# A change to a kernel

A Trainium2 kernel in Tile. Each change is traced through the code before it is run; then its result is given, and at the end why.

## The inputs

From the reference program:

~~~python
D_MODEL = 1024
BATCH = 1
SEQ = 2048
DEPTH = 1
GRID_W = 64
CTX_LEN = 256
N_DIR = 2
CONV_W = 4
EPS = 1e-6
D_MIX = D_MODEL
D_FF = 4 * D_MODEL
GDN_HD = 64
GDN_WIDTH = 3 * D_MODEL // 8
GDN_HEADS = GDN_WIDTH // GDN_HD
GDN_CHUNK = 64
LRU_WIDTH = D_MODEL // 4
LRU_BLOCKS = 4
LRU_BW = LRU_WIDTH // LRU_BLOCKS
LRU_C = 8.0
RWKV_WIDTH = D_MIX - GDN_WIDTH - LRU_WIDTH
RWKV_HD = 64
RWKV_HEADS = RWKV_WIDTH // RWKV_HD
RWKV_DECAY_RANK = 64
RWKV_A_RANK = 64
RWKV_G_RANK = 128
RWKV_GN_EPS = 6.4e-4
RWKV_SIZES = (RWKV_WIDTH, RWKV_WIDTH, RWKV_WIDTH, N_DIR * RWKV_DECAY_RANK, N_DIR * RWKV_A_RANK, RWKV_G_RANK)
RWKV_IN = sum(RWKV_SIZES)
IN_SIZES = (3 * GDN_WIDTH, GDN_WIDTH, N_DIR * GDN_HEADS, N_DIR * GDN_HEADS, LRU_WIDTH, LRU_WIDTH, RWKV_IN)
D_IN = sum(IN_SIZES)
kernel_name = "hybrid_gdn_rglru_rwkv7_prefix_dit"
F32 = jnp.float32
_first_inputs = setup_inputs
_narrow_inputs = setup_inputs
~~~

The reference program's inputs, by name, type and shape:

~~~text
x: float32 [1, 2048, 1024]
c: float32 [1, 1024]
ctx: float32 [1, 256, 1024]
c_ctx: float32 [1024]
ada_w: float32 [1, 1024, 6144]
ada_b: float32 [1, 6144]
norm_mix_pre: float32 [1, 1024]
norm_mix_post: float32 [1, 1024]
norm_ffn_pre: float32 [1, 1024]
norm_ffn_post: float32 [1, 1024]
w_in: float32 [1, 1024, 3608]
gdn_conv: float32 [1, 4, 1152]
gdn_a_log: float32 [1, 2, 6]
gdn_dt_bias: float32 [1, 2, 6]
gdn_norm: float32 [1, 64]
lru_conv: float32 [1, 4, 256]
lru_conv_b: float32 [1, 256]
lru_wa: float32 [1, 2, 4, 64, 64]
lru_ba: float32 [1, 2, 256]
lru_wx: float32 [1, 2, 4, 64, 64]
lru_bx: float32 [1, 2, 256]
lru_lambda: float32 [1, 2, 256]
rwkv_mu: float32 [1, 1536]
rwkv_w0: float32 [1, 2, 384]
rwkv_w_up: float32 [1, 2, 64, 384]
rwkv_a0: float32 [1, 2, 384]
rwkv_a_up: float32 [1, 2, 64, 384]
rwkv_g_up: float32 [1, 128, 384]
rwkv_k_k: float32 [1, 384]
rwkv_k_a: float32 [1, 384]
rwkv_r_k: float32 [1, 6, 64]
rwkv_gn_w: float32 [1, 384]
rwkv_gn_b: float32 [1, 384]
w_out: float32 [1, 1024, 1024]
ffn_up: float32 [1, 1024, 4096]
ffn_down: float32 [1, 4096, 1024]
~~~

## The kernel

This version passes the check below. Parts that the changes do not touch are left out, as marked.

~~~python
from contextlib import ExitStack
from itertools import chain, zip_longest
import concourse.bass as bass
import concourse.tile as tile
from concourse import mybir
F32 = mybir.dt.float32
F32R = mybir.dt.float32r
I32 = mybir.dt.int32
AF = mybir.ActivationFunctionType
ALU = mybir.AluOpType
PSUM = bass.MemoryType.PSUM
DRAM = bass.MemoryType.DRAM
ADD, SUB, MUL = ALU.add, ALU.subtract, ALU.mult
# ... lines 14 to 17 left out
T = SEQ + CTX
NP = 9
# ... lines 20 to 24 left out
GW = 384
LW = 256
RW = 384
C_Z, C_BA, C_LX, C_LG, C_RW = 1152, 1536, 1560, 1816, 2072
NCH = T // 64
# ... lines 30 to 35 stand in the diff
    "ht": ([128, KD, HPAD], F32),
    "modc": ([128, 2, KD], F32),
    "gp2": ([128, D], F32),
    "kq": ([2, 128, NCH, 2, 3, 64], F32),
    "kv": ([2, 128, NCH, 2, 192], F32),
    "zs": ([128, 3, SEQ], F32),
    "ba": ([24, T], F32),
# ... lines 43 to 57 stand in the diff
}
class K:
    def __init__(self, tc, d, es):
        self.tc, self.nc, self.d = tc, tc.nc, d
        nc = self.nc
        self.V, self.A, self.G, self.PE, self.S = nc.vector, nc.scalar, nc.gpsimd, nc.tensor, nc.sync
        self.const = es.enter_context(tc.tile_pool(name="const", bufs=1))
# ... lines 65 to 68 left out
        self.ident = c.tile([128, 128], F32, name="ident")
        self.G.memset(self.ident, 0.0)
        self.G.affine_select(self.ident, self.ident, pattern=[[-1, 128]], compare_op=ALU.not_equal,
# ... lines 72 to 85 left out
    def act(self, out, in_, f, scale=1.0, bias=None, acc=None):
        kw = {}
# ... lines 88 to 107 left out
    def tt(self, e, out, a, b, op):
        return e.tensor_tensor(out=out, in0=a, in1=b, op=op)
    def ts(self, e, out, a, s1, op0, s2=None, op1=None):
# ... lines 111 to 113 left out
    def stt(self, out, a, s, b, op0, op1):
        return self.V.scalar_tensor_tensor(out=out, in0=a, scalar=s, in1=b, op0=op0, op1=op1)
    def rms(self, pool, ss, n, eps):
        V = self.V
# ... lines 118 to 124 left out
        for _ in range(4):
# ... lines 126 to 128 left out
    def mm(self, out, l, r, start=True, stop=True):
        self.last = self.PE.matmul(out, l, r, start=start, stop=stop).ins
    def params(self):
        d, S, tc = self.d, self.S, self.tc
# ... lines 133 to 137 left out
        with tc.tile_pool(name="par", bufs=1) as p, tc.tile_pool(name="parp", bufs=2, space=PSUM) as pp:
            for nm, rows in (("A", rowsA), ("B", rowsB)):
# ... lines 140 to 144 left out
                for k, r in rows:
                    src = d[k]
# ... lines 147 to 160 left out
def ada_first(k, pp, tag):
# ... lines 162 to 170 left out
    with k.tc.tile_pool(name="adaw", bufs=4, reuse_waits="tile") as p:
# ... lines 172 to 192 left out
ADA_W = 128
def ada_part(k, j, q, w):
    c0 = j * D + ADA_W * q
    src = k.d["ada_w"][0, :, c0:c0 + ADA_W].rearrange("(k p) f -> p k f", p=128)
    for a in range(2):
        k.G.dma_start(out=w[a], in_=src[:, 4 * a:4 * a + 4, :])
# ... lines 199 to 208 left out
    k.S.dma_start(out=out, in_=k.d["ada_b"][0:1, j * D + c0:j * D + c0 + ADA_W].to_broadcast([128, ADA_W]))
    k.S.dma_start(out=gr, in_=k.d[gain][0:1, c0:c0 + ADA_W].to_broadcast([128, ADA_W]))
# ... lines 211 to 234 left out
def make_h(k, w, pp, tag):
# ... lines 236 to 238 left out
    k.S.dma_start(out=d["ht"][:, :, 0:2], in_=zf[:, :, 0:2])
    k.S.dma_start(out=d["ht"][:, :, 258:261], in_=zf[:, :, 0:3])
    k.S.dma_start(out=d["ht"][:, :, 2309:2312], in_=zf[:, :, 0:3])
    def load(p):
        xt = []
        for i in range(2):
            t = w.tile([128, D], F32, name="mhx", bufs=2)
            src = d["ctx"][0, 128 * i:128 * i + 128, :] if p == 0 else \
                d["x"][0, 256 * (p - 1) + 128 * i:256 * (p - 1) + 128 * i + 128, :]
            k.S.dma_start(out=t, in_=src)
            xt.append(t)
        return xt
# ... lines 251 to 276 left out
    k.S.dma_start(out=raw, in_=src)
# ... lines 278 to 280 left out
class Proj:
    def __init__(self, k, es, tag, psb=2, u=4, hb=3, raw=4, side="right"):
# ... lines 283 to 315 left out
    def load(self, p):
        k = self.k
        out = []
        o = poff(p)
        for q in range(0, KD, self.u):
            raw, hh, hl = self.raw(F32), self.hp.tile([128, self.u, PW], F32R, name="hh"), self.raw(F32R)
            k.S.dma_start(out=raw, in_=k.d["ht"][:, q:q + self.u, o:o + PW])
            for a in range(0, self.u, 2):
                x = slice(a, a + 2)
                k.A.copy(hh[:, x, :], raw[:, x, :])
                k.tt(k.G, hl[:, x, :], raw[:, x, :], hh[:, x, :], SUB)
            out.append((hh, hl))
        return out
    def parts(self, f, h, a=0, b=PW):
        k = self.k
        ps = self.pp.tile([128, 512], F32, name="proj")
# ... lines 332 to 338 left out
    def products(self, ps, f, h, kk, a, b):
        hh, hl = h[kk // self.u]
        m = self.hi[f].shape[2]
        for n, (w, x) in enumerate(((self.hi[f], hh), (self.hi[f], hl), (self.lo[f], hh))):
            self.k.mm(ps[0:m, 0:b - a], w[:, kk, :], x[:, kk % self.u, a:b], kk == 0 and n == 0, kk == KD - 1 and n == 2)
    def feats(self, fs, h, a=0, b=PW):
        ps = [self.pp.tile([128, 512], F32, name="proj") for _ in fs]
        for kk in range(KD):
            for p, f in zip(ps, fs):
                self.products(p, f, h, kk, a, b)
        return ps
def drain(parts):
    while True:
# ... lines 352 to 356 left out
    k.act(out, ps, AF.Ln, scale=scale, bias=eps)
    k.act(out, out, AF.Exp, scale=-0.5)
def to_rows(k, pool, work, dst, src, tag):
    n = work.tile([128, 2, 2, 3, 64], F32, name="rows", tag=tag, bufs=1)
    for b in range(2):
        ps = pool.tile([128, 3, 2, 64], F32, name="nps", tag="sm")
        for pr in range(3):
            k.PE.transpose(ps[:, pr].rearrange("p a x -> p (a x)"), src[:, pr, 128 * b:128 * b + 128], k.ident)
        (k.A.copy if b == 0 else k.V.tensor_copy)(n[:, :, b], ps.rearrange("p r a x -> p a r x"))
# ... lines 366 to 374 stand in the diff
    c4 = lambda v: v.rearrange("p r (n t) -> p r n t", t=64)
    pj = Proj(k, es, "g", u=2, hb=5, raw=5)
    w = es.enter_context(tc.tile_pool(name="gfw", bufs=2, side="right"))
    gt = chain(gates(k), decays(k, sm))
    rest = ada_rest(k, es.enter_context(k.tc.tile_pool(name="adr", bufs=1, side="right")), sm, "sm")
    def rows(p, y, a):
        to_rows(k, sm, w, d["kv"][0, :, 4 * p:4 * p + 4, a, :], y, "gsq")
    def normed(p, y, sq, s):
        scale = 64.0 if s else 1.0
        k.table("natural_log_exp_and_others")
        for a, b in ((0, 2), (2, 3)):
            ps = sm.tile([128, 2, 256], F32, name="gssq", tag="sm")
            for j in range(a, b):
                k.mm(ps[:, j - a, :], k.ones2, sq[:, j, :])
# ... lines 389 to 391 left out
        k.tt(V, yk.rearrange("p c j t -> p j c t"), c4(y), c4(sq), MUL)
        yr = w.tile([128, 4, 3, 64], F32, name="gyr", bufs=1)
        V.tensor_copy(yr, yk[:, :, :, ::-1])
        for dd, v in enumerate((yk, yr)):
# ... lines 396 to 401 left out
    before = None
    tiles = lambda c: [(c + 128 * j, 128) for j in range(3)]
# ... lines 404 to 439 left out
        for _, p, h in pj.passes([[(C_LX + 128 * j, 128) for j in range(4)]]):
# ... lines 441 to 447 left out
def gdn_gates(k):
    N = 4
    with ExitStack() as es:
        pj = Proj(k, es, "z", psb=2)
        w = es.enter_context(k.tc.tile_pool(name="zfw", bufs=N, side="right"))
        wait = []
        for _, p, h in pj.passes([[(C_Z + 128 * j, 128) for j in range(3)]]):
            for j in range(3 if p else 0):
                ps = yield from pj.parts(j, h, 2, 258)
                x = w.tile([128, 256], F32, name="z")
                k.A.copy(x, ps[:, 0:256])
                wait.append((x, p, j))
                if len(wait) == N - 1 or p == NP - 1 and j == 2:
                    k.table("sigmoid_and_others")
                if k.tables == "sigmoid_and_others":
                    for x, p_, j_ in wait:
                        z = w.tile([128, 256], F32, name="zt", bufs=1)
                        k.act(z, x, AF.Tanh, scale=0.5)
                        k.stt(z, z, 1.0, x, ADD, MUL)
# ... lines 467 to 469 left out
def turns(*parts):
    for _ in zip_longest(*parts):
        yield
def rwkv_out(k, w, pp, tag):
    d, tc, V, A, G, pc = k.d, k.tc, k.V, k.A, k.G, k.pc
    for p in PIECES:
        t = slice(256 * p, 256 * p + 256)
# ... lines 477 to 484 stand in the diff
            ps = pp.tile([128, 2, 256], F32, name="rops", tag=tag)
            for j in range(a, b):
                k.mm(ps[:, j - a, :], k.ones2, y[:, :, j, :])
            for j in range(a, b):
                k.stt(c4(o)[:, j], c4(ps)[:, j - a], -1.0 / 64, y[:, :, j, :], MUL, ADD)
# ... lines 490 to 492 left out
        for a, b in ((0, 2), (2, 3)):
            ps = pp.tile([128, 2, 256], F32, name="rops", tag=tag)
            for j in range(a, b):
                k.mm(ps[:, j - a, :], k.ones2, o2[:, j, :])
# ... lines 497 to 500 left out
        k.S.dma_start(out=o, in_=d["bv"][:, :, t])
        k.tt(G, o2, o2, o, ADD)
        k.tt(G, o2, o2, rg, MUL)
        k.S.dma_start(out=d["ro"][:, :, t], in_=o2)
        yield
def gates(k):
    d, tc, V, A, G = k.d, k.tc, k.V, k.A, k.G
    es = ExitStack()
    p = es.enter_context(tc.tile_pool(name="gt", bufs=1, side="right"))
    def col(name, dd):
        t = p.tile([54, 1], F32, name=f"{name}{dd}")
        k.S.dma_start(out=t, in_=d[name][0, dd, :].rearrange("(h o) -> h o", o=1).unsqueeze(1).to_broadcast([6, 9, 1]))
# ... lines 513 to 518 left out
        k.S.dma_start(out=d["gb"][a, dd].rearrange("h (n t) -> (h n) t", t=256), in_=x)
    msk = p.tile([54, 16, 16], F32, name="msk")
    G.memset(msk, 1.0)
    for dd in range(2):
        b = p.tile([54, 256], F32, name="b", tag=("gsps", "c")[dd])
        k.S.dma_start(out=b, in_=d["ba"][6 * dd:6 * dd + 6, :].rearrange("h (n t) -> (h n) t", t=256))
# ... lines 525 to 528 left out
    for dd in range(2):
# ... lines 530 to 533 left out
        k.S.dma_start(out=x, in_=d["ba"][12 + 6 * dd:18 + 6 * dd, :].rearrange("h (n t) -> (h n) t", t=256))
# ... lines 535 to 555 left out
        pre = p.tile([54, 4, 4], F32, name="pre")
# ... lines 557 to 575 left out
def decays(k, pp):
    d, V, G = k.d, k.V, k.G
    es = ExitStack()
    w = es.enter_context(k.tc.tile_pool(name="gd", bufs=1, side="right"))
    neg = w.tile([128, 64], F32, name="neg")
    rows = w.tile([64, 4, 2, 64], F32, name="rows")
    G.memset(neg, 0.0)
    for h in HALF:
        G.affine_select(neg[h], neg[h], pattern=[[1, 64]], compare_op=ALU.is_ge, fill=-1e30, base=0, channel_multiplier=-1)
    G.memset(rows, 0.0)
    gb = d["gb"][0:3].rearrange("a d h t -> (a d h) t")
    for p in range(NP):
        for par in range(2):
            o = 32 * (1 - par)
            src = gb[par::2, 256 * p:256 * p + 256].rearrange("x (c t) -> x c t", t=64)
            for q in range(2):
                k.S.dma_start(out=rows[o:o + 18, :, q, :], in_=src)
        ps = pp.tile([128, 4, 64], F32, name="gdps", tag="sm")
# ... lines 594 to 596 left out
        for par in range(2):
            V.tensor_copy(cols[HALF[par]], ps[HALF[par], :, 32 * par:32 * par + 18])
        k.S.dma_start(out=d["gc"][:, 4 * p:4 * p + 4], in_=cols)
        yield
        for dd in range(2):
            dm = w.tile([128, 3, 4, 64], F32, name="dm")
            for par in range(2):
                src = d["gb"][0, dd, par::2, 256 * p:256 * p + 256].rearrange("h (c t) -> h c t", t=64)
# ... lines 605 to 617 left out
RW_TILES = [9, 10, 11, 3, 4, 5, 6, 7, 8, 0, 1, 2]
def rwkv_sweep(k, pj, pss, beside):
    d, tc, V, A, G = k.d, k.tc, k.V, k.A, k.G
    pc = k.pc
    with ExitStack() as es:
        c1 = es.enter_context(tc.tile_pool(name="rc", bufs=1, reuse_waits="tile"))
        w = es.enter_context(tc.tile_pool(name="rw", bufs=1, reuse_waits="tile"))
        psn = es.enter_context(tc.tile_pool(name="rsn", bufs=2, space=PSUM))
# ... lines 626 to 644 left out
        for nm in ("rwkv_w_up", "rwkv_a_up", "rwkv_g_up"):
            up = c1.tile([128, RW], F32, name=nm)
            src = d[nm][0]
# ... lines 648 to 651 left out
        c4 = lambda t: t.rearrange("p a (n t) -> p a n t", t=64)
        def lerp(h, fs, outs):
            at = [RW_TILES.index(f) for f in fs]
            tiles = pj.feats(at, h, 1, 259) if fs[-1] == RW_TILES[-1] else (drain(pj.parts(t, h, 1, 259)) for t in at)
# ... lines 656 to 660 left out
        for i, p in enumerate(RW_ORDER):
# ... lines 662 to 670 left out
            if lat:
# ... lines 672 to 674 left out
                for j in range(3):
                    ps = pss.tile([128, 512], F32, name="rps")
                    k.mm(ps[:, 0:256], gup[:, 128 * j:128 * j + 128], x3[:, 2, :])
                    A.copy(g[:, j, :], ps[:, 0:256])
                k.S.dma_start(out=d["rg"][:, :, t0 - 256:t0], in_=g)
# ... lines 680 to 683 left out
            rn = w.tile([128, 3, 256], F32, name="rn", tag="e3")
# ... lines 685 to 688 left out
            for a, b in ((0, 2), (2, 3)):
                ps = pss.tile([128, 2, 256], F32, name="rps")
                for j in range(a, b):
                    k.mm(ps[:, j - a, :], k.ones2, rn[:, j, :])
                k.act(rn[:, a:b, :], ps[:, 0:b - a, :], AF.Ln, bias=1e-6)
            k.act(rn, rn, AF.Exp, scale=-0.5)
            for _ in range(2 if i == 0 else 1):
                next(beside, None)
            for j in range(3):
# ... lines 698 to 707 stand in the diff
                c = w.tile([128, 3, 256], F32, name="c")
                e3 = w.tile([128, 3, 256], F32, name="e3")
                lw = w.tile([128, 3, 256], F32, name="lw")
                ta = w.tile([128, 3, 256], F32, name="ta")
                hs = slice(64 * dd, 64 * dd + 64)
                for up, x, b, o in ((wup, x3[:, 0, :], hw0, lw), (aup, x3[:, 1, :], ha0, ta)):
                    for j in range(3):
                        ps = pss.tile([128, 512], F32, name="rps")
                        k.mm(ps[:, 0:256], up[hs, 128 * j:128 * j + 128], x[hs, :])
                        k.act(o[:, j, :], ps[:, 0:256], AF.Tanh, scale=0.5, bias=b[:, 3 * dd + j:3 * dd + j + 1])
                k.ts(V, lw, lw, -0.5 * E05, MUL, -0.5 * E05, ADD)
                m = fl(rst)[:, dd:dd + 768]
                f = (lambda t: t[:, ::-1]) if dd else (lambda t: t)
                V.tensor_tensor_scan(out=f(fl(c)), data0=f(m), data1=f(fl(lw)), initial=0.0, op0=MUL, op1=ADD)
                k.tt(G, lw, c, lw, SUB)
# ... lines 723 to 732 stand in the diff
                kd = w.tile([128, 3, 256], F32, name=f"kd{dd}")
# ... lines 734 to 748 stand in the diff
                k.tt(G, kds[0], kds[0], r, MUL)
                bv = w.tile([128, 3, 256], F32, name="bv", tag="g")
                for j in range(3):
                    ps = pss.tile([128, 512], F32, name="rps")
                    k.mm(ps[:, 0:256], ork[:, j, :], kds[0][:, j, :])
                    k.tt(V, bv[:, j, :], ps[:, 0:256], v[:, j, :], MUL)
                k.S.dma_start(out=d["bv"][:, :, t0 - 256:t0], in_=bv)
def front(k):
    with ExitStack() as es:
        pj = Proj(k, es, "r", psb=3, u=2, hb=6, raw=6, side="left")
        pss = es.enter_context(k.tc.tile_pool(name="rss", bufs=3, space=PSUM))
        parts = make_h(k, es.enter_context(k.tc.tile_pool(name="mh", bufs=1, side="right")), pss, "rps")
        next(parts)
        ada_first(k, pss, "rps")
        for _ in range(3):
            next(parts)
        pj.weights([(C_RW + 128 * f, 128) for f in RW_TILES])
        rwkv_sweep(k, pj, pss, parts)
def softplus(k, p, x, n, m, tag):
    V = k.V
    e = p.tile([n, m], F32, name=tag + "e")
    r = p.tile([n, m], F32, name=tag + "r")
    s2 = p.tile([n, m], F32, name=tag + "s")
# ... lines 772 to 784 left out
class Lru:
# ... lines 786 to 810 left out
        k.S.dma_start(out=k.d["gg"][:, j, 256 * p - 256:256 * p], in_=u)
    def run(self, es):
        k, w = self.k, self.w
        d, tc, V, A, G, pc = k.d, k.tc, k.V, k.A, k.G, k.pc
        toks = [(0, CTX)] + [(CTX + 512 * i, 512) for i in range(4)]
        c1 = es.enter_context(tc.tile_pool(name="lc", bufs=1, side="right"))
# ... lines 817 to 843 left out
        def scans(j, xc):
            hs = self.x[j][:, 0:SEQ]
            last, seen = [0.0, 0.0], set()
            for g in (slice(0, 2), slice(2, 3), slice(3, 4), slice(4, 5)):
                both = []
                k.table("sigmoid_and_others")
                for dd in range(2):
                    i4 = 2 * dd + j
                    r, iv, th = [c1.tile([128, 768], F32, name=f"{nm}{dd}") for nm in ("lr", "li", "lth")]
                    at, q = [], 0
# ... lines 854 to 881 left out
                for m in range(g.stop - g.start):
                    for dd, (r, iv, th, at, _) in enumerate(both):
                        f = (lambda v: v[:, ::-1]) if dd else (lambda v: v)
                        o, n, _, s = at[m]
                        l = slice(o - CTX, o - CTX + n)
                        first = o > 0 and o not in seen
# ... lines 888 to 913 left out
def chunk_of(dd, n):
    b, i = divmod(n, 4)
    return 4 * piece_of(dd, b) + (i if dd == 0 else 3 - i)
class Lanes:
    def __init__(self, k, es):
        self.k = k
        self.p = es.enter_context(k.tc.tile_pool(name="ln", bufs=1, side="right"))
    def invert(self, mu, y, n, psp, upper=False):
        k = self.k
        V, G, A = k.V, k.G, k.A
        q = [slice(32 * i, 32 * i + 32) for i in range(4)]
        fst, snd = (q[0], q[2]), (q[1], q[3])
        c0, c1 = slice(0, 32), slice(32, 64)
# ... lines 927 to 950 left out
        V.transpose(out=x.rearrange("p u i -> p i u"), in_=yl)
        yield True
        for part, cc in ((slice(0, 128), c1), (fst[0], c0), (fst[1], c0)):
            V.transpose(out=y[part, :, cc].rearrange("p u i -> p i u"), in_=sw(yl[part]))
        for u0 in range(0, n, 16):
            m = min(16, n - u0)
            pc = psp.tile([128, 16, 32], F32, name="lmc", tag="lm")
            for u in range(m):
                for f, s in zip(fst, snd):
                    k.mm(pc[s, u, :], mo[f, u0 + u, :], x[f, u0 + u, :])
            yield False
            c = self.p.tile([128, 16, 32], F32, name="lc")
            for s in snd:
                A.copy(c[s, 0:m, :], pc[s, 0:m, :])
            py = psp.tile([128, 16, 32], F32, name="lmy", tag="lm")
            for u in range(m):
                for f, s in zip(fst, snd):
                    k.mm(py[f, u, :], c[s, u, :], y[s, u0 + u, c1])
            for f in fst:
                A.copy(y[f, u0:u0 + m, c1], py[f, 0:m, :])
            yield False
class Rounds:
    def __init__(self, sizes):
        self.sizes, self.at, self.ends = sizes, [], []
        for q, m in enumerate(sizes):
            self.at += [(q, u) for u in range(m)]
# ... lines 977 to 994 stand in the diff
        if inv is None or held and taken < rounds.free(begun - 3):
            return False
        held = next(inv, None)
        if held is None:
            inv, made = None, begun
        return True
# ... lines 1001 to 1017 stand in the diff
        while made < rounds.need(n):
# ... lines 1019 to 1034 stand in the diff
            if inverse():
                yield
            if next(ahead, False):
                yield
    k.step = NCH
def gdn_mixer(k, es, ln):
    rounds = Rounds([24] + 6 * [32])
    d, tc, V, A, G = k.d, k.tc, k.V, k.A, k.G
    half = HALF
    c1 = es.enter_context(tc.tile_pool(name="gc1", bufs=1, side="right"))
    colt = c1.tile([128, NCH, 18], F32, name="colt")
    k.S.dma_start(out=colt, in_=d["gc"])
    mu = c1.tile([128, 32, 64], F32, name="mu")
    ys = [c1.tile([128, 32, 64], F32, name=f"y{i}") for i in range(2)]
    ld = es.enter_context(tc.tile_pool(name="gld", bufs=2, side="right"))
    w = es.enter_context(tc.tile_pool(name="gmw", bufs=3, side="right"))
    ch = es.enter_context(tc.tile_pool(name="gch", bufs=2, side="right"))
    psg = es.enter_context(tc.tile_pool(name="gpg", bufs=1, space=PSUM, side="right"))
    psl = es.enter_context(tc.tile_pool(name="gpl", bufs=1, space=PSUM, side="right"))
    psc = es.enter_context(tc.tile_pool(name="gpc", bufs=2, space=PSUM, side="right"))
    for t in (mu, *ys):
        G.memset(t, 0.0)
    ee, late = {}, {}
    def gram(dd, n):
        c = chunk_of(dd, n)
        kq = ld.tile([128, 3, 64], F32, name="kq")
        dm = ld.tile([128, 3, 64], F32, name="dm", bufs=3)
        k.S.dma_start(out=kq, in_=d["kq"][dd, :, c, 0])
        k.S.dma_start(out=dm, in_=d["dm"][dd, :, c])
        k.tt(G, dm, dm, colt[:, c, 12 + 3 * dd:15 + 3 * dd].unsqueeze(2).to_broadcast([128, 3, 64]), MUL)
        ps = psg.tile([128, 3, 64], F32, name="gg")
# ... lines 1066 to 1072 stand in the diff
        c = chunk_of(dd, n)
        sl = c % 2
        if n % 2 == 0:
            e = w.tile([128, 3, 128], F32, name="e")
            t = 128 * (c // 2)
            for par in range(2):
                src = d["gb"][3, dd, par::2, t:t + 128].unsqueeze(0).to_broadcast([64, 3, 128])
                k.S.dma_start(out=e[half[par]], in_=src)
            ee[dd] = e
        e = ee[dd][:, :, 64 * sl:64 * sl + 64]
        kq = ld.tile([128, 2, 3, 64], F32, name="kqe", bufs=4)
        qa = ld.tile([128, 2, 3, 64], F32, name="qa", bufs=4)
        kv = ld.tile([128, 2, 3, 64], F32, name="kv", bufs=4)
        kn, vn = kv[:, 0], kv[:, 1]
        dm = ld.tile([128, 3, 64], F32, name="dml", bufs=2)
        k.S.dma_start(out=kq, in_=d["kq"][dd, :, c])
        k.S.dma_start(out=dm, in_=d["dm"][dd, :, c])
        k.S.dma_start(out=kv, in_=d["kv"][dd, :, c].rearrange("p a (r x) -> p a r x", x=64))
        ps = psc.tile([128, 3, 64], F32, name="gps")
        for r in range(3):
            for par in range(2):
                k.mm(ps[half[1 - par], r, :], kq[half[par], 0, r, :], kq[half[par], 1, r, :])
        for par in range(2):
            h, o = half[par], half[1 - par]
            k.tt(V, qa[o, par], ps[o], dm[o], MUL)
            k.tt(G, qa[h, par], kq[h, 1], e[h], MUL)
        k.tt(G, kq[:, 0], kq[:, 0], e, MUL)
        for r in range(3):
            k.act(kn[:, r, :], kn[:, r, :], AF.Copy, scale=colt[:, c, 6 + 3 * dd + r:7 + 3 * dd + r])
        late[dd, n] = (kq, qa, vn, kn, e[:, :, 63:64])
    st = []
    for dd in range(2):
# ... lines 1105 to 1107 left out
    def step(dd, n):
        kq, qa, vn, kn, el = late.pop((dd, n))
        c = chunk_of(dd, n)
        s, s2 = st[dd], ch.tile([128, 2, 3, 64], F32, name=f"s{dd}")
        st[dd] = s2
        z = psc.tile([128, 3, 64], F32, name="gps")
        for r in range(3):
            for par in range(2):
                h, o = half[par], half[1 - par]
                k.mm(z[o, r, :], kq[h, 0, r, :], s[h, par, r, :])
        r_ = ch.tile([128, 3, 64], F32, name=f"r{dd}", bufs=1)
        k.tt(V, r_, vn, z, SUB)
        se = ch.tile([128, 3, 64], F32, name=f"se{dd}", bufs=1)
        for par in range(2):
            h = half[par]
            k.tt(G, se[h], s[h, par], el[h].to_broadcast([64, 3, 64]), MUL)
        yield
        v = psc.tile([128, 3, 64], F32, name="gps")
        for r in range(3):
            for o in half:
                q, u = rounds.lane(dd, n, r)
                k.mm(v[o, r, :], ys[q % 2][o, u, :], r_[o, r, :])
        bt = colt[:, c, 12 + 3 * dd:15 + 3 * dd].unsqueeze(2).to_broadcast([128, 3, 64])
        for par in range(2):
            o = half[1 - par]
            k.tt(V, s[o, par], v[o], bt[o], MUL)
        yield
        ds = psc.tile([128, 3, 64], F32, name="gps")
        for r in range(3):
            for par in range(2):
                h, o = half[par], half[1 - par]
                k.mm(ds[h, r, :], kn[o, r, :], s[o, par, r, :])
        for par in range(2):
            h = half[par]
            k.tt(V, s2[h, par], se[h], ds[h], ADD)
        yield
        if n >= 4:
            out = psl.tile([128, 3, 64], F32, name="gout", tag="lm")
            for r in range(3):
                for par in range(2):
                    k.mm(out[half[par], r, :], s[:, par, r, :], qa[:, par, r, :])
            os = ch.tile([128, 3, 64], F32, name=f"o{dd}")
# ... lines 1150 to 1163 stand in the diff
    G.memset(msk, 1.0)
    for eq in range(2):
# ... lines 1166 to 1270 stand in the diff
    for _ in main:
        owe += k.rate
        while owe >= 1.0:
            owe -= 1.0
# ... lines 1275 to 1288 stand in the diff
            rec = Lru(k, e2)
            yield from lru_features(k, rec)
            with ExitStack() as e3:
                run = rec.run(e3)
                yield next(run)
                first = OutWeights(k, range(6))
                yield from turns(run, chain(gdn_gates(k), first.load(e1)))
        k.rate = rate
        last = OutWeights(k, range(6, KD))
        yield from last.load(e1)
        yield from out_proj(k, e1, {**first.at, **last.at})
PIECES = [3, 4, 2, 5, 1, 6, 0, 7]
class OutWeights:
    def __init__(self, k, rows):
        self.k, self.rows, self.at = k, rows, {}
    def load(self, es):
        k = self.k
        w = es.enter_context(k.tc.tile_pool(name=f"wo{self.rows[0]}", bufs=1))
        for kk in self.rows:
            hi, lo = [w.tile([128, D], F32R, name=f"o{x}{kk}") for x in ("hi", "lo")]
            for c in (slice(a, a + 256) for a in range(0, D, 256)):
                split(k, (k.V, k.G)[kk % 2], k.d["w_out"][0, 128 * kk:128 * kk + 128, c],
                      w.tile([128, 256], F32, name="oraw"), hi[:, c], lo[:, c])
            self.at[kk] = hi, lo
            yield
def out_proj(k, es, wo):
    d, tc, V, A, G = k.d, k.tc, k.V, k.A, k.G
# ... lines 1316 to 1319 left out
    k.S.dma_start(out=mc, in_=d["modc"])
    gp = w.tile([128, D], F32, name="ogp")
    k.S.dma_start(out=gp, in_=d["gp2"])
# ... lines 1323 to 1335 left out
        for dd in range(2):
            k.S.dma_start(out=go[:, dd], in_=d["go"][dd, :, t.start // 64:t.stop // 64])
        for y, src in ((z, d["zs"]), (mx[:, 3:5, :], d["lo"]), (mx[:, 5:8, :], d["ro"])):
# ... lines 1339 to 1342 left out
        ps = pp.tile([128, 3, 128], F32, name="ops")
# ... lines 1344 to 1361 left out
        k.S.dma_start(out=x, in_=d["x"][0, t, :])
# ... lines 1363 to 1390 left out
        k.S.dma_start(out=d["x1"][t, :], in_=x)
# ... lines 1392 to 1412 left out
        k.S.dma_start(out=d["h2"][:, :, tokens(i)], in_=h)
# ... lines 1414 to 1433 left out
def ffn(k):
    d, tc, V, A, G = k.d, k.tc, k.V, k.A, k.G
    NF = DFF // 128
    RB, UB, DB = 3, 4, 5
    with ExitStack() as es:
        pool = lambda name, bufs, **kw: es.enter_context(tc.tile_pool(name=name, bufs=bufs, reuse_waits="tile", side="right", **kw))
# ... lines 1440 to 1502 left out
        for hf in range(2):
            pieces = PIECES[4 * hf:4 * hf + 4]
            accs = [c2.tile([128, D], F32, name=f"facc{tt}") for tt in range(8)]
            for f2 in range(NF // 2):
                if hf == 0 and 4 <= f2 < 4 + D // ADA_W:
                    gate(f2 - 4)
                acts, downs = zip(*[up(2 * f2 + fi, h) for fi in range(2)])
                end = f2 == NF // 2 - 1
                if end and hf == 0:
                    h = tokens(PIECES[4:8])
                for tt in range(8):
                    g, c = tt // 4, slice(128 * (tt % 4), 128 * (tt % 4) + 128)
                    for oh in range(2):
                        s = slice(512 * oh, 512 * oh + 512)
                        ps = pd.tile([128, 512], F32, name="fdn")
                        n = 0
                        for fi in range(2):
                            for a, b in ((0, 0), (0, 1), (1, 0)):
                                k.mm(ps, acts[fi][a][:, g, c], downs[fi][b][:, s], n == 0, n == 5)
                                n += 1
                        if f2 == 0:
                            V.tensor_copy(accs[tt][:, s], ps)
                        else:
                            k.tt(V, accs[tt][:, s], accs[tt][:, s], ps, ADD)
                    if end:
# ... lines 1528 to 1535 stand in the diff
        "lru_wx", "lru_bx", "lru_lambda", "rwkv_mu", "rwkv_w0", "rwkv_w_up", "rwkv_a0", "rwkv_a_up", "rwkv_g_up",
        "rwkv_k_k", "rwkv_k_a", "rwkv_r_k", "rwkv_gn_w", "rwkv_gn_b", "w_out", "ffn_up", "ffn_down"]
def kernel(**inputs):
    import numpy as _np
    import concourse.bacc as _bacc
# ... lines 1541 to 1548 left out
    with tile.TileContext(nc, schedule_with_timeline_sim=True) as tc, ExitStack() as es:
        dr = es.enter_context(tc.tile_pool(name="dr", bufs=1, space=DRAM))
# ... lines 1551 to 1555 left out
~~~

## The check

Each version is built for the chip and then run in the instruction-level simulator with its race detector on. The run must end, and the outputs must be finite and agree with the reference within bounds. A version can fail by a data race, a semaphore race, a deadlock, NaN or inf, wrong values, a read of memory that it has not written, or a refusal by the build. The simulator fills memory that was never written with NaN and refuses most reads of bytes that still belong to an earlier tile. Tile gives a tile its slot at its first write; tiles of one tag take their slots in the order in which the code first writes them, while other ready work may be reordered; a deadlock over slots is found when the kernel is built.

## Change 1, to the kernel above

~~~diff
--- before.py
+++ after.py
@@ -30,6 +30,9 @@
 HALF = (slice(0, 64), slice(64, 128))
 TABLED = (AF.Exp, AF.Ln, AF.Tanh, AF.Sigmoid, AF.Silu, AF.Sqrt)
 E05 = 0.6065306597126334
+def steps_of(dd, p):
+    b = p if dd == 0 or p == 0 else NP - p
+    return slice(4 * b, 4 * b + 4)
 def poff(p):
     return 0 if p == 0 else 259 + 256 * (p - 1)
 SCRATCH = {
@@ -43,15 +46,14 @@
     "gb": ([4, 2, 6, T], F32),
     "gc": ([128, NCH, 18], F32),
     "dm": ([2, 128, NCH, 3, 64], F32),
-    "pk": ([2, 128, NCH, 3, 4, 64], F32),
-    "we": ([2, 128, 3, NCH], F32),
-    "vr": ([2, 128, NCH, 2, 192], F32),
+    "pk": ([128, NCH, 2, 3, 4, 64], F32),
+    "vr": ([128, NCH, 2, 192], F32),
     "bv": ([128, 3, SEQ], F32),
     "rg": ([128, 3, SEQ], F32),
     "gg": ([128, 2, SEQ], F32),
     "lo": ([128, 2, SEQ], F32),
     "ro": ([128, 3, SEQ], F32),
-    "yo": ([2, 128, NCH - 4, 3, 64], F32),
+    "yo": ([128, 2, NCH - 4, 3, 64], F32),
     "go": ([2, 128, NCH - 4, 3, 64], F32),
     "x1": ([SEQ, D], F32),
     "h2": ([128, KD, SEQ], F32),
@@ -366,9 +368,14 @@
     for c in range(2):
         for par in range(2):
             k.S.dma_start(out=dst[HALF[1 - par], c::2, :], in_=n[HALF[c], par].rearrange("p b r x -> p b (r x)"))
-def backwards(k, rows):
-    to, src = [rows(i).rearrange("(a t) c x -> a t (c x)", t=64) for i in (1, 0)]
-    k.S.dma_start(out=to, in_=src[:, ::-1, :])
+def backwards(k, rows, turn=False):
+    if not turn:
+        to, src = [rows(i).rearrange("(a t) c x -> a t (c x)", t=64) for i in (1, 0)]
+        k.S.dma_start(out=to, in_=src[:, ::-1, :])
+        return
+    for c in range(4):
+        to, src = [rows(i)[:, j].rearrange("(a t) x -> a t x", t=64) for i, j in ((1, 3 - c), (0, c))]
+        k.S.dma_start(out=to, in_=src[:, ::-1, :])
 def gdn_features(k, es, sm):
     d, tc, V, A, G = k.d, k.tc, k.V, k.A, k.G
     cw = k.pc["gdn_conv"]
@@ -477,8 +484,8 @@
         y, o, rg = [w.tile([128, 3, 256], F32, name=f"ro{n}") for n in range(3)]
         y0, c4 = y, lambda v: v.rearrange("p r (c t) -> p r c t", t=64)
         y, y2 = [x.rearrange("p r t -> p (r t)").rearrange("p (c r t) -> p c r t", r=3, t=64) for x in (y, o)]
-        for x, src in ((y, d["yo"][0]), (y2, d["yo"][1])):
-            k.S.dma_start(out=x, in_=src[:, 4 * p:4 * p + 4])
+        for x, src in ((y, d["yo"][:, 0, 4 * p:4 * p + 4]), (y2, d["yo"][:, 1, 28 - 4 * p:32 - 4 * p][:, ::-1])):
+            k.S.dma_start(out=x.rearrange("p c r t -> p c (r t)"), in_=src.rearrange("p c r t -> p c (r t)"))
         k.S.dma_start(out=rg, in_=d["rg"][:, :, t])
         k.tt(G, y, y, y2, ADD)
         for a, b in ((0, 2), (2, 3)):
@@ -698,10 +705,9 @@
                 k.stt(kk[:, j, :], kx[:, j, :], pc["rwkv_k_k"][:, j:j + 1], rn[:, j, :], MUL, MUL)
             three(6, v)
             three(0, r)
-            vr = d["vr"][0, :, 4 * p:4 * p + 4]
-            to_rows(k, psn, w, vr[:, :, 0, :], v, "c")
-            k.S.dma_start(out=vr[:, :, 1, :], in_=vr[:, :, 0, :])
-            backwards(k, lambda i: d["vr"][i, :, 4 * p:4 * p + 4].rearrange("p c a x -> p c (a x)"))
+            vr = lambda dd: d["vr"][:, steps_of(dd, p), dd]
+            to_rows(k, psn, w, vr(0), v, "c")
+            backwards(k, vr, True)
             kds = []
             for dd in range(2):
                 pk = w.tile([128, 4, 3, 4, 64], F32, name="pk")
@@ -723,10 +729,8 @@
                 k.act(e3, c, AF.Exp, scale=-1.0)
                 k.act(lw, lw, AF.Exp)
                 k.act(c, c, AF.Exp)
-                we = w.tile([128, 3, 4], F32, name="we", bufs=2)
-                V.tensor_copy(we, c4(c)[:, :, :, 0 if dd else 63])
-                k.S.dma_start(out=d["we"][dd, :, :, 4 * p:4 * p + 4], in_=we)
-                rv = (lambda t: t[:, :, :, ::-1]) if dd else (lambda t: t)
+                rv = (lambda t: t[:, :, ::-1, ::-1]) if dd else (lambda t: t)
+                V.tensor_copy(k.wend[:, steps_of(dd, p), dd, :].rearrange("p n r -> p r n"), rv(c4(c))[:, :, :, 63])
                 at = lambda a: pk[:, :, :, a, :].rearrange("p n r t -> p r n t")
                 k.tt(V, at(0), rv(c4(kk)), rv(c4(lw)), MUL)
                 k.tt(V, at(3), rv(c4(r)), rv(c4(c)), MUL)
@@ -734,15 +738,13 @@
                 for j in range(3):
                     k.ts(V, kd[:, j, :], ta[:, j, :], ka5[:, j:j + 1], MUL, kb5[:, j:j + 1], ADD)
                 k.tt(G, kd, kd, kx, MUL)
-                k.tt(V, at(1), rv(c4(kd)), rv(c4(e3)), MUL)
+                k.tt(V, at(2), rv(c4(kd)), rv(c4(e3)), MUL)
                 for j in range(3):
                     k.stt(e3[:, j, :], kk[:, j, :], -0.5, e3[:, j, :], MUL, MUL)
                 for j in range(3):
-                    k.stt(pk[:, :, j, 2, :], rv(c4(ta))[:, j], 1.0, rv(c4(e3))[:, j], ADD, MUL)
-                k.S.dma_start(out=d["pk"][dd, HALF[1], 4 * p:4 * p + 4], in_=pk[HALF[1]])
-                for a, to in enumerate((0, 2, 1, 3)):
-                    k.S.dma_start(out=d["pk"][dd, HALF[0], 4 * p:4 * p + 4, :, to, :].rearrange("p n r t -> p (n r) t"),
-                                  in_=pk[HALF[0], :, :, a, :].rearrange("p n r t -> p (n r) t"))
+                    k.stt(pk[:, :, j, 1, :], rv(c4(ta))[:, j], 1.0, rv(c4(e3))[:, j], ADD, MUL)
+                k.S.dma_start(out=d["pk"][:, steps_of(dd, p), dd].rearrange("p n r a t -> p n (r a t)"),
+                              in_=pk.rearrange("p n r a t -> p n (r a t)"))
                 kds.append(kd)
             if lat:
                 k.tt(G, kds[0], kds[0], kds[1], ADD)
@@ -977,18 +979,18 @@
             self.ends.append(len(self.at))
     def lane(self, dd, n, r):
         return self.at[6 * n + 3 * dd + r]
-    def runs(self, dd, n):
+    def runs(self, first, n):
         r = 0
-        while r < 3:
-            q, u = self.lane(dd, n, r)
-            m = min(3 - r, self.sizes[q] - u)
+        while r < n:
+            q, u = self.at[first + r]
+            m = min(n - r, self.sizes[q] - u)
             yield q, slice(u, u + m), slice(r, r + m), u + m == self.sizes[q]
             r += m
     def need(self, n):
         return self.lane(1, n, 2)[0] + 1
     def free(self, q):
         return -(-self.ends[q] // 6) if q >= 0 else 0
-def chains(k, rounds, gram, load, lanes, step, lead):
+def chains(k, rounds, gram, load, lanes, step, lead, early):
     inv, begun, made, held, taken = None, 0, 0, False, 0
     def inverse():
         nonlocal inv, made, held
@@ -1001,17 +1003,16 @@
     def operands():
         nonlocal inv, begun, held
         for n in range(NCH):
-            for dd in range(2):
-                while 2 * n + dd >= 2 * taken + lead:
-                    yield False
-                for q in gram(dd, n):
-                    yield True
-                    if q is not None:
-                        while inv is not None:
-                            if not inverse():
-                                yield False
-                        inv, begun, held = lanes(q, rounds.sizes[q]), begun + 1, False
-                        inverse()
+            while n >= taken + lead:
+                yield False
+            for q in gram(n):
+                yield True
+                if q is not None:
+                    while inv is not None:
+                        if not inverse():
+                            yield False
+                    inv, begun, held = lanes(q, rounds.sizes[q]), begun + 1, False
+                    inverse()
     ahead = operands()
     loaded = 0
     for n in range(NCH):
@@ -1019,16 +1020,14 @@
             a, b = next(ahead, False), inverse()
             assert a or b
             yield
-        while loaded < min(n + 2, NCH) and loaded == 0:
-            for dd in range(2):
-                load(dd, loaded)
+        while loaded < min(n + early, NCH):
+            load(loaded)
             loaded += 1
         k.step = n
-        for m, _ in enumerate(zip(*[step(dd, n) for dd in range(2)])):
+        for m, _ in enumerate(step(n)):
             yield
             if m == 1 and loaded < NCH:
-                for dd in range(2):
-                    load(dd, loaded)
+                load(loaded)
                 loaded += 1
             if m == 3:
                 taken = n + 1
@@ -1066,7 +1065,7 @@
         for r in range(3):
             for par in range(2):
                 k.mm(ps[half[1 - par], r, :], kq[half[par], r, :], kq[half[par], r, :])
-        for q, u, r, end in rounds.runs(dd, n):
+        for q, u, r, end in rounds.runs(6 * n + 3 * dd, 3):
             k.stt(mu[:, u, :], ps[:, r, :], -1.0, dm[:, r, :], MUL, MUL)
             yield q if end else None
     def load(dd, n):
@@ -1150,14 +1149,17 @@
             A.copy(os[:, :, ::-1] if dd else os, out)
             k.S.dma_start(out=d["go"][dd, :, c - 4], in_=os)
         yield
-    return chains(k, rounds, gram, load, lambda q, m: ln.invert(mu, ys[q % 2], m, psl), step, 20)
+    def both(f):
+        return lambda n: [f(dd, n) for dd in range(2)]
+    return chains(k, rounds, lambda n: chain(*both(gram)(n)), both(load), lambda q, m: ln.invert(mu, ys[q % 2], m, psl),
+                  lambda n: zip(*both(step)(n)), 10, 1)
 def rwkv_mixer(k, es, ln, psg):
-    rounds = Rounds(9 * [24])
+    rounds = Rounds([24] + 6 * [32])
     d, tc, V, A, G = k.d, k.tc, k.V, k.A, k.G
     half = HALF
     c1 = es.enter_context(tc.tile_pool(name="rc1", bufs=1))
-    ld = es.enter_context(tc.tile_pool(name="rld", bufs=16))
-    ch = es.enter_context(tc.tile_pool(name="rch", bufs=2))
+    ld = es.enter_context(tc.tile_pool(name="rld", bufs=3))
+    ch = es.enter_context(tc.tile_pool(name="rch", bufs=1))
     psl = es.enter_context(tc.tile_pool(name="rpl", bufs=1, space=PSUM))
     psc = es.enter_context(tc.tile_pool(name="rpc", bufs=2, space=PSUM))
     msk = c1.tile([128, 2, 64], F32, name="msk")
@@ -1166,105 +1168,108 @@
         for h in half:
             G.affine_select(msk[h, eq, :], msk[h, eq, :], pattern=[[1, 64]], compare_op=ALU.is_ge,
                             fill=0.0, base=eq - 1, channel_multiplier=-1)
+    mask = lambda h, eq: msk[h, eq:eq + 1, :].to_broadcast([h.stop - h.start, 6, 64])
     mu = c1.tile([128, 32, 64], F32, name="mu")
     ys = [c1.tile([128, 32, 64], F32, name=f"y{i}") for i in range(2)]
     for t in (mu, *ys):
         G.memset(t, 0.0)
-    wend = c1.tile([128, 2, 3, NCH], F32, name="wend")
-    k.S.dma_start(out=wend, in_=d["we"].rearrange("d p r c -> p d r c"))
-    pre, late = {}, {}
-    def gram(dd, n):
-        c = chunk_of(dd, n)
-        am = ld.tile([128, 2, 3, 64], F32, name="am")
-        zl = ld.tile([128, 2, 3, 64], F32, name="zl")
-        pk = ld.tile([128, 3, 4, 64], F32, name="pk", bufs=2)
-        k.S.dma_start(out=pk, in_=d["pk"][dd, :, c])
-        ges = [psg.tile([128, 3, 128], F32, name=f"rg{par}", tag="sm") for par in range(2)]
-        for r in range(3):
-            for h, ge in zip(half, ges):
-                k.mm(ge[:, r, :], pk[h, r, 1:3, :].rearrange("p a t -> p (a t)"), pk[h, r, 0:4:3, :])
-        for par, ge in enumerate(ges):
+    all_ = slice(0, 128)
+    late, states = {}, {}
+    units = [(u, par) for u in range(6) for par in range(2)]
+    def gram(n):
+        pb = ld.tile([128, 6, 2, 64], F32, name="pb")
+        k.S.dma_start(out=pb.rearrange("p u a t -> p u (a t)"),
+                      in_=d["pk"][:, n, :, :, 0:2, :].rearrange("p e r a t -> p (e r) (a t)"))
+        ps = psg.tile([128, 6, 64], F32, name="rm", tag="sm")
+        for u, par in units:
+            h = half[par]
+            k.mm(ps[h, u, :], pb[h, u, 1, :], pb[h, u, 0, :])
+        for q, at, u, end in rounds.runs(6 * n, 6):
+            A.copy(mu[:, at, :], ps[:, u, :])
+            yield q if end else None
+    def values(n):
+        sv = ld.tile([128, 4, 6, 64], F32, name="sv")
+        to, vr = sv.rearrange("p a u x -> p a (u x)"), d["vr"][:, n].rearrange("p e x -> p (e x)")
+        k.S.dma_start(out=to[half[1], 0:2], in_=vr[half[1]].unsqueeze(1).to_broadcast([64, 2, 384]))
+        k.S.dma_start(out=to[half[0], 2], in_=vr[half[0]])
+        k.S.dma_start(out=to[half[1], 3], in_=vr[half[0]])
+        states[n] = sv
+    def load(n):
+        pk = ld.tile([128, 6, 4, 64], F32, name="pk")
+        k.S.dma_start(out=pk.rearrange("p u a t -> p (u a t)"), in_=d["pk"][:, n].rearrange("p e r a t -> p (e r a t)"))
+        values(n)
+        if n == 0:
+            for par in range(2):
+                G.memset(states[0][half[par], 2 * par], 0.0)
+        zl = ld.tile([128, 2, 6, 64], F32, name="zl")
+        am = ld.tile([128, 2, 6, 64], F32, name="am")
+        ps = psg.tile([128, 6, 64], F32, name="rkp", tag="sm")
+        for u, par in units:
+            k.mm(ps[half[1 - par], u, :], pk[half[par], u, 2, :], pk[half[par], u, 0, :])
+        for par in range(2):
             h, o = half[par], half[1 - par]
             A.copy(zl[h, par], pk[h, :, 0, :])
-            k.tt(V, am[:, par], ge[:, :, 64:128], msk[:, 1:2, :].to_broadcast([128, 3, 64]), MUL)
-            k.tt(V, zl[o, par], ge[o, :, 0:64], msk[o, 0:1, :].to_broadcast([64, 3, 64]), MUL)
-        pre[dd, n] = (am, zl)
-        for q, u, r, end in rounds.runs(dd, n):
-            for h, ge in zip(half, ges):
-                A.copy(mu[h, u, :], ge[h, r, 0:64])
-            yield q if end else None
-    def values(dd, n):
-        return d["vr"][dd, :, chunk_of(dd, n)].rearrange("p a (r x) -> p a r x", x=64)
-    st = []
-    for dd in range(2):
-        s = ch.tile([128, 2, 3, 64], F32, name=f"s{dd}")
-        k.S.dma_start(out=s, in_=values(dd, 0))
+            k.tt(V, zl[o, par], ps[o], mask(o, 0), MUL)
+        ps = [psg.tile([128, 6, 64], F32, name=f"rbk{par}", tag="sm") for par in range(2)]
+        for u, par in units:
+            h = half[par]
+            k.mm(ps[par][:, u, :], pk[h, u, 1:3, :].rearrange("p a t -> p (a t)"), pk[h, u, 3, :])
         for par in range(2):
-            G.memset(s[half[par], par], 0.0)
-        st.append(s)
-    def load(dd, n):
-        c = chunk_of(dd, n)
-        uv = ld.tile([128, 2, 3, 64], F32, name="uv", bufs=3)
-        k.S.dma_start(out=uv, in_=values(dd, n))
-        kbr = ld.tile([128, 3, 3, 64], F32, name="kbr", bufs=4)
-        k.S.dma_start(out=kbr, in_=d["pk"][dd, :, c, :, 1:4, :])
-        kw, rt = kbr[:, :, 0:2, :], kbr[:, :, 2, :]
-        kbn = ld.tile([128, 3, 128], F32, name="kbn", bufs=3)
-        k.tt(G, kw, kw, wend[:, dd, :, c:c + 1].unsqueeze(3).to_broadcast([128, 3, 2, 64]), MUL)
-        tp = psc.tile([128, 3, 128], F32, name="rps")
-        for r in range(3):
-            k.PE.transpose(tp[:, r, :], kw[:, r].rearrange("p a t -> p (a t)"), k.ident)
-        A.copy(kbn, tp)
-        late[dd, n] = (*pre.pop((dd, n)), kbn, uv, rt)
-    def step(dd, n):
-        am, zl, kbn, uv, rt = late.pop((dd, n))
-        c = chunk_of(dd, n)
-        s, s2 = st[dd], ch.tile([128, 2, 3, 64], F32, name=f"s{dd}")
-        st[dd] = s2
-        if n + 1 < NCH:
-            k.S.dma_start(out=s2, in_=values(dd, n + 1))
-        z = psc.tile([128, 3, 64], F32, name="rps")
-        for r in range(3):
-            for par in range(2):
-                k.mm(z[half[par], r, :], zl[:, par, r, :], s[:, par, r, :])
-        zz = ch.tile([128, 3, 64], F32, name=f"zz{dd}", bufs=1)
+            k.tt(V, am[:, par], ps[par], mask(all_, 1), MUL)
+        kw = ld.tile([128, 6, 128], F32, name="kw", bufs=2)
+        k.tt(G, kw, pk[:, :, 1:3, :].rearrange("p u a t -> p u (a t)"),
+             k.wend[:, n].rearrange("p e r -> p (e r)").unsqueeze(2).to_broadcast([128, 6, 128]), MUL)
+        kbn = ld.tile([128, 6, 128], F32, name="kbn")
+        for dd in range(2):
+            tp = psg.tile([128, 3, 128], F32, name="rtp", tag="sm")
+            for r in range(3):
+                k.PE.transpose(tp[:, r, :], kw[:, 3 * dd + r, :], k.ident)
+            A.copy(kbn[:, 3 * dd:3 * dd + 3, :], tp)
+        late[n] = am, zl, kbn, pk
+    def step(n):
+        am, zl, kbn, pk = late.pop(n)
+        sv = states.pop(n)
+        z = psc.tile([128, 6, 64], F32, name="rps")
+        for u, par in units:
+            k.mm(z[half[par], u, :], zl[:, par, u, :], sv[:, 2 * par, u, :])
+        zz = ch.tile([128, 6, 64], F32, name="zz")
         V.tensor_copy(zz, z)
-        se = ch.tile([128, 3, 64], F32, name=f"se{dd}", bufs=1)
+        se = ch.tile([128, 6, 64], F32, name="se")
         for par in range(2):
             h = half[par]
-            k.tt(G, se[h], s[h, par], wend[h, dd, :, c:c + 1].to_broadcast([64, 3, 64]), MUL)
-        yield
-        u = psc.tile([128, 3, 64], F32, name="rps")
-        for r in range(3):
-            for h in half:
-                q, at = rounds.lane(dd, n, r)
-                k.mm(u[h, r, :], ys[q % 2][h, at, :], zz[h, r, :])
-        V.tensor_copy(uv[half[0], 0], u[half[0]])
-        A.copy(uv[half[1], 1], u[half[1]])
-        yield
-        ds = psc.tile([128, 3, 64], F32, name="rps")
-        for r in range(3):
+            k.tt(G, se[h], sv[h, 2 * par],
+                 k.wend[h, n].rearrange("p e r -> p (e r)").unsqueeze(2).to_broadcast([64, 6, 64]), MUL)
+        yield
+        us = [psc.tile([128, 6, 64], F32, name="rps") for _ in range(2)]
+        for u, par in units:
+            h = half[par]
+            q, at = rounds.at[6 * n + u]
+            k.mm(us[par][half[0], u, :], ys[q % 2][h, at, :], zz[h, u, :])
+        V.tensor_copy(sv[half[0], 1], us[0][half[0]])
+        A.copy(sv[half[0], 3], us[1][half[0]])
+        yield
+        if n + 1 < NCH:
+            ds = psc.tile([128, 6, 64], F32, name="rps")
+            for u, par in units:
+                h = half[par]
+                k.mm(ds[h, u, :], kbn[:, u, h], sv[:, 2 * par + 1, u, :])
             for par in range(2):
                 h = half[par]
-                k.mm(ds[h, r, :], kbn[:, r, h], uv[:, par, r, :])
-        for par in range(2):
-            h = half[par]
-            k.tt(V, s2[h, par], se[h], ds[h], ADD)
+                k.tt(V, states[n + 1][h, 2 * par], se[h], ds[h], ADD)
         yield
         if n >= 4:
-            out = psl.tile([128, 3, 64], F32, name="rout", tag="lm")
-            for r in range(3):
-                for par in range(2):
-                    h = half[par]
-                    k.mm(out[h, r, :], s[h, par, r, :], rt[h, r, :], r == 0, False)
-            for r in range(3):
-                for par in range(2):
-                    k.mm(out[half[par], r, :], uv[:, par, r, :], am[:, par, r, :], False, r == 2)
-            os = ch.tile([128, 3, 64], F32, name=f"o{dd}")
-            A.copy(os[:, :, ::-1] if dd else os, out)
-            k.S.dma_start(out=d["yo"][dd, :, c - 4], in_=os)
-        yield
-    return chains(k, rounds, gram, load, lambda q, m: ln.invert(mu, ys[q % 2], m, psl, True), step, 16)
+            out = psl.tile([128, 6, 64], F32, name="rout", tag="lm")
+            for u, par in units:
+                h = half[par]
+                k.mm(out[h, u, :], sv[h, 2 * par, u, :], pk[h, u, 3, :], u == 0, False)
+            for u, par in units:
+                k.mm(out[half[par], u, :], sv[:, 2 * par + 1, u, :], am[:, par, u, :], False, u == 5)
+            os = ch.tile([128, 2, 3, 64], F32, name="o", bufs=2)
+            A.copy(os[:, 0], out[:, 0:3])
+            A.copy(os[:, 1, :, ::-1], out[:, 3:6])
+            A.dma_start(out=d["yo"][:, :, n - 4].rearrange("p e r t -> p e (r t)"), in_=os.rearrange("p e r t -> p e (r t)"))
+        yield
+    return chains(k, rounds, gram, load, lambda q, m: ln.invert(mu, ys[q % 2], m, psl, True), step, 12, 2)
 def weave(k, main, side, rate):
     k.step, k.rate = -1, rate
     owe = 0.0
@@ -1275,14 +1280,13 @@
             next(side, None)
     for _ in side:
         pass
-def middle(k, rates=(0.95, 1.0, 0.7)):
-    with ExitStack() as e1:
-        ln = Lanes(k, e1)
-        with ExitStack() as es:
-            sm = es.enter_context(k.tc.tile_pool(name="msm", bufs=3, space=PSUM))
-            weave(k, rwkv_mixer(k, es, ln, sm), gdn_features(k, es, sm), rates[0])
-        with ExitStack() as es:
-            weave(k, gdn_mixer(k, es, ln), others(k, rates[2]), rates[1])
+def mixed(k, ln, rate=0.95):
+    with ExitStack() as es:
+        sm = es.enter_context(k.tc.tile_pool(name="msm", bufs=3, space=PSUM))
+        weave(k, rwkv_mixer(k, es, ln, sm), gdn_features(k, es, sm), rate)
+def rest(k, ln, rates=(1.0, 0.7)):
+    with ExitStack() as es:
+        weave(k, gdn_mixer(k, es, ln), others(k, rates[1]), rates[0])
 def others(k, rate):
     with ExitStack() as e1:
         with ExitStack() as e2:
@@ -1528,8 +1532,13 @@
                         last(hf, tt, accs[tt], pieces)
 def body(tc, d, es):
     k = K(tc, d, es)
-    front(k)
-    middle(k)
+    with ExitStack() as e2:
+        with ExitStack() as e1:
+            k.wend = e1.enter_context(tc.tile_pool(name="we", bufs=1)).tile([128, NCH, 2, 3], F32, name="wend")
+            front(k)
+            ln = Lanes(k, e2)
+            mixed(k, ln)
+        rest(k, ln)
     ffn(k)
 _INS = ["x", "c", "ctx", "c_ctx", "ada_w", "ada_b", "norm_mix_pre", "norm_mix_post", "norm_ffn_pre", "norm_ffn_post",
         "w_in", "gdn_conv", "gdn_a_log", "gdn_dt_bias", "gdn_norm", "lru_conv", "lru_conv_b", "lru_wa", "lru_ba",
~~~

### Trace

1. Hunks in order.
- `steps_of(dd, p)`: maps a piece to chunk indices in processing order.
- SCRATCH: `pk` becomes [128, NCH, 2, 3, 4, 64], `vr` [128, NCH, 2, 192], `yo` [128, 2, 32, 3, 64]; `we` is removed.
- `backwards(turn=True)`: four DRAM-to-DRAM DMAs, reversing chunk order and rows.
- `rwkv_out`: reads `yo` direction 1 with chunks reversed.
- `rwkv_sweep`: `vr` by step, `k.wend` in SBUF, `rv` reverses chunks too, `pk` slots 1 and 2 swapped, one DMA.
- `Rounds.runs(first, n)`; `chains` takes per-step callbacks and `early`.
- `gdn_mixer`: wraps with `both`, lead 10, early 1.
- `rwkv_mixer`: both directions merged into 6 units. Tags of `ld` are now `pb`, `sv`, `pk`, `zl`, `am`, `kbn` (bufs 3) and `kw` (bufs 2); PSUM tags `sm` (3), `rps` (2), `lm` (1).
- `middle` splits into `mixed` and `rest`; `body` opens pool `we` in `e1` and `Lanes` in `e2`.

2. Step indices. T = 2304, NCH = 36, NP = 9. For dd=1, p=1 gives b=8, steps 32..35, and p=8 gives steps 4..7. With `rv` reversing n, step 4+i holds chunk 35-i. `piece_of` is left out, but backward order 35, 34, ... fits `3 - i`. For p=0, steps 0..3 hold chunks 3..0. `backwards` writes `vr(1)[:, 3-c]` from `vr(0)[:, c]`, the same reversal. `wend` takes `rv(c4(c))[:, :, :, 63]`, which is original t=0 for dd=1, as before. All nine pieces and both directions fill `wend`.

3. `yo`. Step n writes index n-4 for both directions. For dd=1, latent chunk L sits at step 35-L, index 31-L. Piece p needs L = 4p..4p+3, indices 31-4p down to 28-4p. The slice `28-4p:32-4p` reversed gives exactly these: p=0 gives 31..28, p=7 gives 3..0. The `(r t)` run stays contiguous and only the DRAM-side step is negative.

4. Does the `pk` layout agree with its readers? Slots are now 0=kk, 1=b, 2=kd, 3=r on both halves. The old `mu[h]` was `ge[h, r, 0:64]`: for half 0 the stored order put b in slot 1 (rows 0..63); for half 1 b was slot 2 (rows 64..127). So mu = bᵀkk, matching `mm(ps[h,u], pb[h,u,1], pb[h,u,0])`. The old `zl[o]` was kdᵀkk; the new one uses slots 2 and 0 into `ps[half[1-par]]`. Both agree.

5. `sv` contents. `values` writes V of `vr[half[1]]` to `sv[half1, 0:2]`, `vr[half[0]]` to `sv[half0, 2]`, and `vr[half[0]]` to `sv[half1, 3]`. `to_rows` puts par's V on `HALF[1-par]`, so `vr[half1]` is V of par 0 and `vr[half0]` is V of par 1.
- Slot 0: state on half0, V0 on half1.
- Slot 2: V1 on half0, state on half1.
- Slots 1 and 3: u on half0, V0 and V1 on half1.

`am[:, par]` and `kbn` now have b rows on partitions 0..63 and kd rows on 64..127 for both parities, pairing with [u; V]. The broadcast has a step of 0 on the source only. The Trainium skill, page "DMA: Bandwidth & Descriptors", allows a repeating source. The state halves are memset at n=0, and otherwise written by `k.tt(V, states[n + 1][h, 2 * par], ...)` before step n+1 reads them. Every byte of `sv` has a writer.

6. Load order. With early=2, n=0 loads 0 and 1; at m==1 of step 0 it loads 2; step n loads n+2. `states[n+1]` exists at step n. The last load is 35, in step 33, and step 35 skips `ds`. Load n+2 reuses the slot of load n-1, whose readers were all emitted in step n-1. Three buffers suffice.

7. PSUM slots. In `load`, `rkp` is read before `rbk0` and `rbk1`, both are read before `rtp`, and each `rtp` is copied at once. At most two are live without a yield. `gram` holds `rm` across yields. Rounds are 24, then 32s, ending at 24, 56, 88, 120, ...; 56 = 6·9+2 splits gram(9). `rm` can then stay live across a `yield True` of `operands`, with its last `A.copy` unemitted. Meanwhile loads and `gdn_features` cycle `sm`, leaving two free slots, and the `rbk` pair needs two. `rows` and `normed` in `gdn_features` show no yield between a write and its read, though most of that function is left out, as is the body of `decays` around `gdps`. Since slots come from a free pool, no printed line gives a cycle. The `us` pair takes both `rps` slots after `z` is copied, and `ds` follows the copies.

8. Lanes buffers. `mu` is overwritten for round q+1 only after `inverse()` has run once on round q. The same hand-over stood before, with its first lines left out. `ys[q % 2]` reuse is held by `rounds.free`. With lead 12, step 4 needs round 1, ending in gram(9), and 9 < 4+12. Step 9 needs round 2, ending in gram(14), within reach. With held true and begun=3, free(0)=4 ≤ taken. The `assert a or b` holds.

9. Row tiles in one bank. The Trainium skill, page "PSUM — Partial Sum Buffer", says two TensorE writes at once from different row tiles of one tiling mode into one bank and quadrant collide.
- `rm`: rows h write partitions h, different quadrants.
- `rkp`: rows h write o, different quadrants.
- `rbk`: one tile per par.
- `us`: both write `half[0]`, but into separate tiles, so separate banks.
- `z`, `ds`: full 128-row matmuls.
- `out`: the first loop ends with rows half1 into half1, and the second begins with full rows into half0. The next matmul, full rows into half1, accumulates on partitions the 64-row tile wrote. It runs on 128 rows and that tile on 64, so these are not row tiles of one tiling mode.

No two engines read one bank together: V reads `us[0]` and A reads `us[1]`.

10. Accumulation in `out`. `start` is set at u==0 for each par, clearing bits over that half's quadrants only. Units 1..5 overwrite on clear bits, and the second loop adds. [128, 6, 64] fp32 is 1536 bytes, inside one 2 KiB bank. `stop` only at u==5 of the second loop follows the old form.

11. Operands. Two-input V instructions take PSUM plus SBUF at the same start partition. `pk[:, :, 1:3, :]` merges `(a t)` contiguously. GpSimd touches SBUF only. `A.dma_start` is a plain fp32 copy from the ACT queue; Tile orders it after both `A.copy` writes to `os`.

12. Space. In `ld`, per partition: `pb` 3×3072, `sv`, `pk`, `zl`+`am` 3×6144 each, `kw` 2×3072, `kbn` 3×3072, giving 79,872 bytes. The old figure was 16×3072 + 6144 + 4608 + 9216 + 4608 = 73,728. The pool `ch` goes from about 12 KiB to 6 KiB, so the net is about even. `wend` adds 864 bytes during `front`, whose total cannot be formed from the printed lines.

13. Pools. `we` is left-side and closes after `mixed`, its last user. `ln` is right-side, opened after `front` has closed its pools, and outlives `we` on the other side. The GDN path keeps its order: lead 10 equals 2n+dd ≥ 2·taken+20 at dd=0, and early=1 loads only step 0.

14. No certain fault is found. The possible ones are a slot deadlock on `sm` while `rm` is held across a round boundary, and the 864 bytes of `wend` in `front`. The riskiest new access is the pair of row-tile matmuls into `half[0]`, closed by `us = [psc.tile(...) for _ in range(2)]`. The forecast is a pass.

Verdict before the run: it passes the check (chance of passing: 66 in 100).

### Result

The version passed the check.

## Why change 1 passed

A near version failed with a data race:

~~~text
PsumBankConflict: PSUM bank conflict (core 0): PE WRITE(rbk_6346) and the earlier PE WRITE(rbk_6346) both use PSUM bank 1, partitions 0-31, and nothing orders them: the earlier instruction is PE instruction #3132 and engine PE is only synchronized with PE instructions through #3107. PSUM collision: two Tensor Engine matmuls from different row tiles (stationary operands at SBUF partitions 0 and 64, tiling mode 64x128) write the same PSUM bank quadrant (partitions 0-127 and 0-127) without ordering. The PE array runs different row tiles of one tiling mode concurrently; on trn2 this is NRT error 1004 (PSUM_COLLISION) at 4 or more fp32 columns per matmul and silently wrong sums at 1-2 columns.
[cut]
~~~

From that version to this one (the hunks that bear on the fault; 2 others are left out):

~~~diff
--- before.py
+++ after.py
@@ -1211,11 +1211,10 @@
             A.copy(zl[h, par], pk[h, :, 0, :])
             k.tt(V, zl[o, par], ps[o], mask(o, 0), MUL)
-        for dd in range(2):
-            ps = psg.tile([128, 2, 3, 64], F32, name="rbk", tag="sm")
-            for r in range(3):
-                for par in range(2):
-                    h, u = half[par], 3 * dd + r
-                    k.mm(ps[:, par, r, :], pk[h, u, 1:3, :].rearrange("p a t -> p (a t)"), pk[h, u, 3, :])
-            k.tt(V, am[:, dd].rearrange("p a r t -> p (a r) t"), ps.rearrange("p a r t -> p (a r) t"), mask(all_, 1), MUL)
+        ps = [psg.tile([128, 6, 64], F32, name=f"rbk{par}", tag="sm") for par in range(2)]
+        for u, par in units:
+            h = half[par]
+            k.mm(ps[par][:, u, :], pk[h, u, 1:3, :].rearrange("p a t -> p (a t)"), pk[h, u, 3, :])
+        for par in range(2):
+            k.tt(V, am[:, par], ps[par], mask(all_, 1), MUL)
         kw = ld.tile([128, 6, 128], F32, name="kw", bufs=2)
         k.tt(G, kw, pk[:, :, 1:3, :].rearrange("p u a t -> p u (a t)"),
@@ -1242,12 +1241,11 @@
                  k.wend[h, n].rearrange("p e r -> p (e r)").unsqueeze(2).to_broadcast([64, 6, 64]), MUL)
         yield
-        for dd in range(2):
-            us = psc.tile([128, 2, 3, 64], F32, name="rps")
-            for r in range(3):
-                for par in range(2):
-                    h, u = half[par], 3 * dd + r
-                    q, at = rounds.at[6 * n + u]
-                    k.mm(us[half[0], par, r, :], ys[q % 2][h, at, :], zz[h, u, :])
-            (A.copy if dd else V.tensor_copy)(sv[half[0], 1::2, 3 * dd:3 * dd + 3, :], us[half[0]])
+        us = [psc.tile([128, 6, 64], F32, name="rps") for _ in range(2)]
+        for u, par in units:
+            h = half[par]
+            q, at = rounds.at[6 * n + u]
+            k.mm(us[par][half[0], u, :], ys[q % 2][h, at, :], zz[h, u, :])
+        V.tensor_copy(sv[half[0], 1], us[0][half[0]])
+        A.copy(sv[half[0], 3], us[1][half[0]])
         yield
         if n + 1 < NCH:
~~~

The place most open to failure is the pair of matmuls whose stationary operands start at SBUF partitions 0 and 64 but whose outputs cover the same PSUM partitions. The deciding rule is in the Trainium skill, page "PSUM — Partial Sum Buffer", and the message states it too: different row tiles of one tiling mode may not write one bank and quadrant without ordering.

The near version allocated one tile per direction, `ps = psg.tile([128, 2, 3, 64], F32, name="rbk", tag="sm")`, 2·3·64·4 = 1536 bytes per partition in one bank. Its inner loop over `par` sent `pk[h, u, 1:3, :]` from both halves into `ps[:, par, r, :]`. That matches the message: two writes of `rbk_6346` in bank 1, tiling mode 64x128, partitions 0-127 both times. Disjoint columns do not help.

The passing version splits by parity: `ps = [psg.tile([128, 6, 64], F32, name=f"rbk{par}", tag="sm") for par in range(2)]`. Both tiles are live together, so they hold separate banks, and each bank sees one row tile.

The near version's `us[half[0], par, r, :]` has the same pattern and would likely collide as well (not shown: the message names only `rbk`). `us = [psc.tile([128, 6, 64], F32, name="rps") for _ in range(2)]` closes it. The pass covers the simulator only.

On a chip. No chip run of this version is shown, and a pass in the simulator leaves that open.

The trace in hindsight. One sentence of step 11 is too wide: the two-input V instructions of `rwkv_mixer` take PSUM plus SBUF, but the changed ones in `rwkv_sweep`, such as `k.tt(V, at(2), rv(c4(kd)), rv(c4(e3)), MUL)`, read two SBUF tiles. Both start at partition 0, so the verdict is unaffected.

Step 9 decided it: it applied the row-tile rule to the PSUM tiles of `rwkv_mixer` (all but `rtp`, whose transposes read all 128 partitions) and closed `rbk` with "one tile per par". Step 14 ranked `us` as riskiest, while the near version's message names `rbk`; the hazard is the same.

The result settles the doubts of step 7 (no slot deadlock on `sm`) and step 12 (864 bytes of `wend` fit). It shows that the detector accepts the `out` sequence, whose closing argument in step 9 was an inference.

Steps 2 (`piece_of`), 7 (`gdn_features`, `decays`), 8 (`invert`) and 12 (`front`) rested on left-out lines.

To carry over. When a change merges units into one PSUM tile, list for each matmul the start partition of its stationary operand and the partitions it writes. Where operands at partitions 0 and 64 write the same quadrants in one tiling mode and nothing orders them, check that each has its own PSUM tile, whatever the columns.
